# Adaptive-norm hybrid of attention and gated linear attention, then mLSTM

A Trainium2 kernel in Tile, and a series of changes to it. Each change is traced through the code, then its result is given.

The kernel processes two 128-row tiles of `x` and two of `ctx` through one hybrid block (rotary attention plus a two-direction gated linear attention) and an MLP, then an mLSTM block. Modulation rows come from `w_ada`: `modulation` builds the first shift and scale, while `row_sums` with `cols_out` or `row_out` builds the later `sc2`, `sh2` and the gate `gt1`. Dense products run on TensorE as high and low float32r parts into PSUM banks tagged `A` and `S`, with `T` for transposes and smaller products; ScalarE and VectorE evacuate them into SBUF tiles. Those tiles come from tags with fixed slot counts, for example 22 for `s4`, 4 for `f4` and 1 for `r4`. Tile derives the waits between accesses to a tile from the order in which the code reads and writes it, and reuses a slot once all accesses to its previous tile are done.

## The inputs

The reference program's inputs, by name, type and shape:

~~~text
x: float32 [1, 256, 1024]
c: float32 [1, 1024]
ctx: float32 [1, 256, 1024]
c_ctx: float32 [1024]
w_ada: float32 [1, 1024, 6144]
b_ada: float32 [1, 6144]
norm1: float32 [1, 1024]
w_in: float32 [1, 1024, 6688]
q_norm: float32 [1, 128]
k_norm: float32 [1, 128]
w_gk_fwd: float32 [1, 16, 512]
b_gk_fwd: float32 [1, 512]
w_gk_bwd: float32 [1, 16, 512]
b_gk_bwd: float32 [1, 512]
gla_norm: float32 [1, 256]
w_br_attn: float32 [1, 1024, 1024]
w_br_gla: float32 [1, 1024, 1024]
w_out: float32 [1, 1024, 1024]
norm2: float32 [1, 1024]
w_mlp1: float32 [1, 1024, 4096]
w_mlp2: float32 [1, 4096, 1024]
p_2: float32 [1, 1, 256, 256]
norm_mix_2: float32 [1, 1024]
norm_mlp_2: float32 [1, 1024]
norm_ple_2: float32 [1, 1024]
norm_final_2: float32 [1024]
mlstm_w_in_2: float32 [1, 1024, 3088]
mlstm_b_gates_2: float32 [1, 4, 4]
mlstm_head_norm_2: float32 [1, 1024]
mlstm_w_out_2: float32 [1, 1024, 1024]
pool_w_in_2: float32 [0, 1024, 1024]
pool_w_grp_2: float32 [0, 4, 256, 256]
pool_scale_2: float32 [0, 1024]
pool_w_out_2: float32 [0, 1024, 1024]
mlp_w1_2: float32 [1, 1024, 4096]
mlp_w2_2: float32 [1, 4096, 1024]
ple_w_2: float32 [1, 256, 1024]
ple_gate_w_2: float32 [1, 1024, 1024]
ple_gate_b_2: float32 [1, 1024]
~~~

## The kernel

This version passes the check below. Parts that the changes do not touch are left out, as marked.

~~~python
from contextlib import ExitStack
import numpy as np
import concourse.bass as bass
import concourse.tile as tile
from concourse import mybir
from concourse._compat import with_exitstack
F32 = mybir.dt.float32
F32R = mybir.dt.float32r
AF = mybir.ActivationFunctionType
ALU = mybir.AluOpType
AX = mybir.AxisListType
PSUM = bass.MemoryType.PSUM
P = 128
D = 1024
KT = D // P
EPS = 1e-6
NEG = -1e30
LEVELS = (64, 32, 16, 8, 4, 2, 1)
C_AK, C_GK, C_GV, C_LR, C_AQ, C_GQ, C_GO, C_GA, C_GG = 0, 512, 1024, 2048, 2080, 3104, 3616, 4640, 5664
def shape_tables():
    t = np.arange(P)
    ident = np.eye(P, dtype=np.float32)
# ... lines 23 to 48 left out
def hybrid_then_mlstm_kernel(ctx, tc, a, out):
    nc = tc.nc
    cst = ctx.enter_context(tc.tile_pool(name="cst", bufs=1))
    wp = ctx.enter_context(tc.tile_pool(name="wp", bufs=5))
    sl = ctx.enter_context(tc.tile_pool(name="sl", bufs=2))
    sm = ctx.enter_context(tc.tile_pool(name="sm", bufs=64))
    ps = ctx.enter_context(tc.tile_pool(name="ps", bufs=4, space=PSUM))
    NB = {"s4": 22, "f4": 4, "r4": 1, "s2": 8, "f2": 3, "m2": 4, "j1": 2, "raw": 3, "wh": 4, "wl": 4}
    NP = {"A": 4, "S": 2, "T": 2}
    def slab(tag, shape, name, dt=F32):
        return sl.tile(shape, dt, tag=tag, name=name, bufs=NB[tag])
    def s4(shape, name, dt=F32):
        return slab("s4", shape, name, dt)
    def f4(shape, name, dt=F32):
        return slab("f4", shape, name, dt)
    def s2(shape, name, dt=F32):
        return slab("s2", shape, name, dt)
    def r4(shape, name, dt=F32):
        return slab("r4", shape, name, dt)
    def f2(shape, name, dt=F32):
        return slab("f2", shape, name, dt)
    def m2(shape, name, dt=F32):
        return slab("m2", shape, name, dt)
    def junk(n, name):
        return slab("j1", [P, n], name, mybir.dt.bfloat16)
    def small(shape, name, dt=F32):
        return sm.tile(shape, dt, tag="sm", name=name)
    def bank(tag, name):
        return ps.tile([P, 512], F32, tag=tag, name=name, bufs=NP[tag])
# ... lines 78 to 80 left out
    ones = cst.tile([P, P], F32, name="ones")
    nc.gpsimd.memset(ones, 1.0)
    mhalf = cst.tile([P, 16], F32, name="mhalf")
    nc.gpsimd.memset(mhalf, -0.5)
    def rsqrt(dst, src, n, scale=1.0):
        w = src.shape[-1]
        v = small([P, w], "ms")
        k = 1.0 / (scale * scale)
        nc.vector.tensor_scalar(v, src, k / n, k * EPS, op0=ALU.mult, op1=ALU.add)
        nc.gpsimd.tensor_tensor(dst, v, mhalf[:, 0:w], op=ALU.pow)
    def mean_square(src, acc):
        jk = junk(src.shape[-1], "sqjunk")
        nc.scalar.activation(jk, src, AF.Square, scale=D ** -0.5, accum_out=acc)
    def rstd(a_, b_, name):
        v = small([P, 1], "ms")
        nc.vector.tensor_scalar(v, a_, b_, EPS, op0=ALU.add, op1=ALU.add)
        r = small([P, 1], name)
        nc.gpsimd.tensor_tensor(r, v, mhalf[:, 0:1], op=ALU.pow)
        return r
    def row_rstd(src, name):
        ss = small([P, 2], "ss")
        for c in range(2):
            mean_square(src[:, halfs[c]], ss[:, c:c + 1])
        return rstd(ss[:, 0:1], ss[:, 1:2], name)
    def split(h, l, src):
        nc.scalar.copy(h, src)
        nc.vector.tensor_sub(l, src, h.bitcast(F32))
    def brow(row):
        return row.partition_broadcast(P)
    def w_load(w, r0, c0, n, name):
        raw = wp.tile([P, 2, 512], F32, tag="raw", name=f"r_{name}", bufs=NB["raw"])
        dma(raw[:, :, 0:n], w[r0:r0 + 2 * P, c0:c0 + n].rearrange("(k p) f -> p k f", p=P))
        return raw
    def w_unit(w, r0, c0, n, name, slabs=False):
        raw = w_load(w, r0, c0, n, name)
        if slabs:
            wh, wl = (s4([P, 2, 512], f"{x}_{name}", F32R) for x in "hl")
        else:
            wh = wp.tile([P, 2, 512], F32R, tag="wh", name=f"h_{name}", bufs=NB["wh"])
            wl = wp.tile([P, 2, 512], F32R, tag="wl", name=f"l_{name}", bufs=NB["wl"])
        split(wh[:, :, 0:n], wl[:, :, 0:n], raw[:, :, 0:n])
        return wh, wl
    def mm3(o, lh, ll, rh, rl, start, stop):
        nc.tensor.matmul(o, lh, rh, start=start, stop=False)
        nc.tensor.matmul(o, lh, rl, start=False, stop=False)
        nc.tensor.matmul(o, ll, rh, start=False, stop=stop)
    class Act:
        def __init__(self, name, nk=KT, alloc=s4):
            self.t = [[alloc([P, min(4, nk), 256], f"{name}{x}{i}", F32R) for i in range((nk + 3) // 4)] for x in "hl"]
        def all(self, x, k):
            return self.t[x][k // 4][:, k % 4, :]
        def lhs(self, x, k, t):
            return self.t[x][k // 4][:, k % 4, t * P:t * P + P]
        def put(self, src, k0, n, t):
            s = slice(k0 % 4, k0 % 4 + n)
            h, l = (self.t[x][k0 // 4][:, s, t * P:t * P + P] for x in range(2))
            split(h, l, src)
    def tok(*acts):
        return [(A, t) for A in acts for t in range(2)]
    def dense(toks, w, c0, n, name, accs=None, r0=0, ks=range(KT), first=True, last=True, by_tile=False):
        if accs is None:
            accs = [bank("A", f"a_{name}{i}") for i in range(len(toks))]
        pairs_ = [(ks[i], ks[i + 1]) for i in range(0, len(ks), 2)]
        us = [w_unit(w, r0 + P * k0, c0, n, f"{name}{k0}") for k0, _ in pairs_]
        def go(i, u):
            A, t = toks[i]
            wh, wl = us[u]
            for j, k in enumerate(pairs_[u]):
                mm3(accs[i][:, 0:n], A.lhs(0, k, t), A.lhs(1, k, t), wh[:, j, 0:n], wl[:, j, 0:n],
                    first and k == ks[0], last and k == ks[-1])
        order = [(i, u) for u in range(len(us)) for i in range(len(toks))]
        if by_tile:
            order.sort()
        for i, u in order:
            go(i, u)
        return accs
    later = []
    def flush():
        while later:
            later.pop(0)()
    def dense_rows(A, w, c0, name, accs=None, after=None, tail=512):
        if accs is None:
            a0 = [bank("A", f"a_{name}{c}0") for c in range(2)]
# ... lines 164 to 181 left out
    def dense_t(A, w, c0, nf, name, tag="A"):
        bs = [bank(tag, f"t_{name}{i}") for i in range((nf + 1) // 2)]
        for u in range(KT // 2):
            wh, wl = w_unit(w, 2 * P * u, c0, nf * P, f"{name}{u}")
            for f in range(nf):
                o = bs[f // 2][:, (f % 2) * 256:(f % 2) * 256 + 256]
                s = slice(f * P, f * P + P)
                for j in range(2):
# ... lines 190 to 192 left out
                    nc.tensor.matmul(o, wh[:, j, s], A.all(1, k), start=False, stop=False, **kw)
                    nc.tensor.matmul(o, wl[:, j, s], A.all(0, k), start=False, stop=k == KT - 1, **kw)
        return bs
    def transposes(src, name, n=4):
        b = bank("T", f"tr_{name}")
        for j in range(n):
            nc.tensor.transpose(b[:, j * P:j * P + P], src[:, j * P:j * P + P], ident)
        return b[:, 0:n * P].rearrange("p (k t) -> p k t", k=n)
    def to_T(src, A, t, name):
        for g in range(2):
            A.put(transposes(src[:, halfs[g]], f"{name}{g}"), 4 * g, 4, t)
    w_ada, b_ada, w_in = a["w_ada"], a["b_ada"], a["w_in"]
    vst = s2([64, P], "vst")
    dma(vst, a["k_vecs"])
    base = cst.tile([P, 7 * P], F32, name="base")
# ... lines 208 to 213 left out
    def load_rows(src, name):
        ts_ = []
        for t in range(2):
            v = s4([P, D], f"{name}{t}")
            dma(v, src[t * P:t * P + P, :])
            ts_.append(v)
        return ts_
    vt_ps = bank("T", "vt_ps")
    nc.tensor.transpose(vt_ps[:, 0:64], vst, ident[0:64, 0:64])
    vT = cst.tile([P, 64], F32, name="vT")
    nc.vector.tensor_copy(vT, vt_ps[:, 0:64])
    n1T, badaT = vT[:, 16:24], vT[:, 24:40]
    en = small([P, 16], "en")
    nc.vector.tensor_scalar(en, vT[:, 0:16], -80.0, None, op0=ALU.max)
    nc.scalar.activation(en, en, AF.Exp, scale=-1.0)
    nc.vector.tensor_scalar(en, en, 1.0, None, op0=ALU.add)
    nc.vector.reciprocal(en, en)
    silu = cst.tile([P, 16], F32, name="silu")
    nc.vector.tensor_mul(silu, vT[:, 0:16], en)
    s4r = cst.tile([P, 8, 4], F32R, name="s4r")
    sv = silu.rearrange("p (v k) -> p k v", v=2)
    s4v = s4r.rearrange("p k (v s) -> p k v s", s=2)
    nc.vector.tensor_copy(s4v[:, :, :, 0], sv)
    nc.vector.tensor_sub(s4v[:, :, :, 1], sv, s4v[:, :, :, 0].bitcast(F32))
    hx, hc = Act("hx"), Act("hc")
    def normalise(rows, nm):
        for t in range(2):
            r = row_rstd(rows[t], f"rs_{nm}{t}")
            nc.vector.tensor_scalar(rows[t], rows[t], r, None, op0=ALU.mult)
    def modulation(qt):
        acc = bank("S", f"ada{qt}")
        for q in (1, 0):
            c0 = q * 1024 + qt * 256
            for u in range(2):
                src = w_ada[512 * u:512 * u + 512, c0:c0 + 256].rearrange("(k p) f -> p k f", p=P)
                o = acc[0:4, q * 256:q * 256 + 256]
                if (q + u) % 2 == 0:
                    raw = f4([P, 4, 256], f"r_ada{qt}{q}{u}")
                    dma(raw, src)
                    for j in range(4):
                        k = 4 * u + j
                        nc.tensor.matmul(o, s4r[:, k, :].bitcast(F32), raw[:, j, :], start=k == 0, stop=k == 7)
                    continue
                raw = wp.tile([P, 4, 256], F32, tag="raw", name=f"r_ada{qt}{q}{u}", bufs=NB["raw"])
                dma(raw, src)
                wh = s4([P, 4, 256], f"h_ada{qt}{q}{u}", F32R)
                wl = s4([P, 4, 256], f"l_ada{qt}{q}{u}", F32R)
                split(wh, wl, raw)
                for j in range(4):
                    k = 4 * u + j
                    nc.tensor.matmul(o, s4r[:, k, :], wh[:, j, :], start=k == 0, stop=False)
                    nc.tensor.matmul(o, s4r[:, k, :], wl[:, j, :], start=False, stop=k == 7)
        arow = s2([4, 512], f"arow{qt}")
        nc.scalar.copy(arow, acc[0:4, :])
        tb = bank("T", f"adaT{qt}")
        for j in range(4):
            nc.tensor.transpose(tb[:, 4 * j:4 * j + 4], arow[:, j * P:j * P + P], ident[0:4, 0:4])
        md = small([P, 4, 2], f"md{qt}")
        nc.vector.tensor_reduce(md, tb[:, 0:16].rearrange("p (b v s) -> p b v s", v=2, s=2), axis=AX.X, op=ALU.add)
        shift = cst.tile([P, 2, 2], F32, name=f"shift{qt}")
        scale = cst.tile([P, 2, 2], F32, name=f"scale{qt}")
        bsl = [badaT[:, q * 8 + qt * 2:q * 8 + qt * 2 + 2].unsqueeze(2).to_broadcast([P, 2, 2]) for q in range(2)]
        nc.vector.tensor_add(shift, md[:, 0:2, :], bsl[0])
        nc.vector.tensor_add(scale, md[:, 2:4, :], bsl[1])
        n1b = n1T[:, qt * 2:qt * 2 + 2].unsqueeze(2).to_broadcast([P, 2, 2])
        nc.vector.scalar_tensor_tensor(scale, scale, 1.0, n1b, op0=ALU.add, op1=ALU.mult)
        return shift, scale
    def modulated(rows, A, v, qt, md, nm):
        shift, scale = md
        b = bank("T", f"{nm}T{qt}")
        for i in range(2):
            k = 2 * qt + i
            for t in range(2):
                nc.tensor.transpose(b[:, i * 256 + t * P:i * 256 + t * P + P], rows[t][:, k * P:k * P + P], ident)
        tmp = f2([P, 2, 256], "modtmp")
        for i in range(2):
            nc.scalar.activation(tmp[:, i, :], b[:, i * 256:i * 256 + 256], AF.Identity, scale=scale[:, i, v:v + 1],
                                 bias=shift[:, i, v:v + 1])
        s = slice(2 * qt % 4, 2 * qt % 4 + 2)
        h, l = (A.t[z][qt // 2][:, s, :] for z in range(2))
        nc.vector.tensor_copy(h, tmp)
        nc.vector.tensor_sub(l, tmp, h.bitcast(F32))
    xt, all4 = tok(hx), tok(hx, hc)
    accgk = [bank("A", f"a_gk{i}") for i in range(4)]
    mds = [modulation(0)]
    xs = load_rows(a["x"], "xs")
    normalise(xs, "x")
    cs = load_rows(a["ctx"], "cs")
    normalise(cs, "c")
    mds.append(modulation(1))
    for qt in range(4):
        modulated(xs, hx, 0, qt, mds[qt], "x")
        modulated(cs, hc, 1, qt, mds[qt], "c")
        if qt < 2:
            mds.append(modulation(qt + 2))
        dense(all4, w_in, C_GK, 512, f"gk{qt}", accs=accgk, ks=(2 * qt, 2 * qt + 1), first=qt == 0, last=qt == 3)
    gk = [f4([P, 2, 512], f"gk{v}") for v in range(2)]
    with tc.high_priority():
        for i in range(4):
            nc.scalar.copy(gk[i // 2][:, i % 2, :], accgk[i])
    dma(base[:, P:], a["k_base"][:, P:])
    mats = cst.tile([P, 18, P], F32R, name="mats")
    for q in range(3):
        mraw = r4([P, 6, P], "mraw")
        dma(mraw, a["k_mats"][:, q * 768:q * 768 + 768].rearrange("p (m t) -> p m t", t=P))
        nc.scalar.copy(mats[:, q * 6:q * 6 + 6, :], mraw)
    m_f, m_b, t_f, t_b = mats[:, 0:8, :], mats[:, 8:16, :], mats[:, 16, :], mats[:, 17, :]
    onesr = cst.tile([P, P], F32R, name="onesr")
    nc.vector.tensor_copy(onesr, ones)
    masks = cst.tile([P, 7, P], mybir.dt.uint8, name="masks")
    mraw = r4([P, 7, P], "mraw")
    dma(mraw, a["k_masks"].rearrange("p (m t) -> p m t", t=P))
    nc.vector.tensor_copy(masks, mraw)
    wlr = s2([P, KT, 64], "wlr")
    nc.gpsimd.memset(wlr, 0.0)
    for d in range(2):
        dma(wlr[:, :, 32 * d:32 * d + 16], w_in[:, C_LR + 16 * d:C_LR + 16 * d + 16].rearrange("(k p) f -> p k f", p=P))
    wlrh = s2([P, KT, 64], "wlrh", F32R)
    wlrl = s2([P, KT, 64], "wlrl", F32R)
    split(wlrh, wlrl, wlr)
    wgk = s4([65, 2, 512], "wgk")
    nc.gpsimd.memset(wgk, 0.0)
    for d, (w, b) in enumerate((("w_gk_fwd", "b_gk_fwd"), ("w_gk_bwd", "b_gk_bwd"))):
        dma(wgk[32 * d:32 * d + 16, d, :], a[w])
        dma(wgk[64:65, d, :], a[b])
    lrT = s2([65, 512], "lrT")
    nc.gpsimd.memset(lrT[64:65, :], 1.0)
    lps = bank("S", "lps")
    for v, A in ((1, hc), (0, hx)):
        o = lps[0:64, v * 256:v * 256 + 256]
        for k in range(KT):
            mm3(o, wlrh[:, k, :], wlrl[:, k, :], A.all(0, k), A.all(1, k), k == 0, k == KT - 1)
        nc.scalar.copy(lrT[0:64, v * 256:v * 256 + 256], o)
    gg = [[None, None], [None, None]]
    for v in (1, 0):
        for d in range(2):
            zz = s4([P, 2, 512], f"zz{v}{d}")
            tt = s4([P, 2, 512], f"tt{v}{d}")
            for t in range(2):
                b = bank("S", f"z{v}{d}{t}")
                nc.tensor.matmul(b, lrT[:, v * 256 + t * P:v * 256 + t * P + P], wgk[:, d, :], start=True, stop=True)
                nc.vector.tensor_scalar(zz[:, t, :], b, 0.0, None, op0=ALU.min)
                nc.scalar.activation(tt[:, t, :], b, AF.Abs)
            nc.scalar.activation(tt, tt, AF.Exp, scale=-1.0)
            nc.scalar.activation(tt, tt, AF.Ln, bias=1.0)
            nc.vector.tensor_sub(zz, zz, tt)
            gg[v][d] = (s4([P, 2, 512], f"gh{v}{d}", F32R), s4([P, 2, 512], f"gl{v}{d}", F32R))
            nc.vector.tensor_copy(gg[v][d][0], zz)
            nc.vector.tensor_sub(gg[v][d][1], zz, gg[v][d][0].bitcast(F32))
    gkT = s4([P, 4, 256], "gkT")
    for t in range(2):
        nc.scalar.copy(gkT[:, :, t * P:t * P + P], transposes(gk[0][:, t, :], f"gkT{t}"))
    def decayed_keys(v, d, tiles, t, name):
        b = bank("S", f"ek_{name}")
        terms = [((t_f, t_b)[d], t)]
        if tiles == 2 and t == d:
            terms.append((onesr, 1 - t))
        n = 0
        for m, j in terms:
            for g in gg[v][d]:
                nc.tensor.matmul(b, m, g[:, j, :], start=n == 0, stop=n == 2 * len(terms) - 1)
                n += 1
        e = s2([P, 512], f"e_{name}")
        nc.scalar.activation(e, b, AF.Exp, scale=1.0 / 16)
        nc.vector.tensor_mul(e, e, gk[v][:, t, :])
        return e
    kc = [[decayed_keys(1, d, 2, t, f"c{d}{t}") for t in range(2)] for d in range(2)]
    def weighted_rows(acc, q, hf, alloc):
        c0 = 1024 * q + 512 * hf
        for k in range(KT):
            raw = alloc([P, 512], f"mr{q}{hf}{k}")
            dma(raw, w_ada[P * k:P * k + P, c0:c0 + 512])
            if k == 0:
                nc.vector.tensor_scalar(acc, raw, silu[:, k:k + 1], None, op0=ALU.mult)
            else:
                nc.vector.scalar_tensor_tensor(acc, raw, silu[:, k:k + 1], acc, op0=ALU.mult, op1=ALU.add)
    def row_sums(q, alloc, name, raws=m2):
        row = alloc([P, D], name)
        for hf in range(2):
            weighted_rows(row[:, halfs[hf]], q, hf, raws)
        return row
    def row_out(q, row, tag, raws=m2):
        for hf in range(2):
            acc = row[:, halfs[hf]]
            b = bank(tag, f"modb{q}{hf}")
            nc.tensor.matmul(b, ones, acc, start=True, stop=True)
            bb = raws([P, 512], f"bb{q}{hf}")
            dma(bb, brow(b_ada[0, 1024 * q + 512 * hf:1024 * q + 512 * hf + 512]))
            nc.vector.tensor_add(acc, b, bb)
        return row
    def cols_out(q, row, dst, tag):
        b = bank(tag, f"modc{q}")
        for j in range(8):
            nc.tensor.matmul(b[:, j:j + 1], row[:, j * P:j * P + P], ones[:, 0:1], start=True, stop=True)
        nc.vector.tensor_add(dst, b[:, 0:8], vT[:, 48 + (q - 3) * 8:56 + (q - 3) * 8])
    acc = dense(all4, w_in, C_AK, 512, "akv")
    ka = s4([P, 4, 2, P], "ka")
    va = s4([P, 4, 256], "va")
    ssk = small([P, 8], "ssk")
    with tc.high_priority():
        for i in range(4):
            nc.scalar.copy(ka[:, i, :, :], acc[i][:, 0:256].rearrange("p (h d) -> p h d", h=2))
            nc.scalar.copy(va[:, i, :], acc[i][:, 256:512])
    def rope_tables(wrow, name):
        c = s2([P, 2, P], f"rc{name}")
        s = s2([P, 2, P], f"rs{name}")
        nc.vector.tensor_mul(c, ropec, wrow.unsqueeze(1).to_broadcast([P, 2, P]))
        sv_, rv = (z.rearrange("p t (x h f) -> p t x h f", x=2, h=2) for z in (s, ropes))
        wv = wrow.rearrange("p (x h f) -> p x h f", x=2, h=2)
        for h in range(2):
            for xx in range(2):
                nc.vector.tensor_mul(sv_[:, :, xx, h, :], rv[:, :, xx, h, :],
                                     wv[:, xx, 1 - h, :].unsqueeze(1).to_broadcast([P, 2, 32]))
        return c, s
    wqk = cst.tile([P, 2, P], F32, name="wqk")
    for i, nm in enumerate(("q_norm", "k_norm")):
        dma(wqk[:, i, :], brow(a[nm][0, :]))
    def rope(dst, src, cs_, t, n, name):
        c, s = (z[:, t, :] for z in cs_)
        tmp = s2([P, n, P], f"rt{name}")
        tv, iv = (z.rearrange("p n (x h f) -> p n x h f", x=2, h=2) for z in (tmp, src))
        sv_ = s.rearrange("p (x h f) -> p x h f", x=2, h=2)
        for h in range(2):
            for xx in range(2):
                nc.vector.tensor_mul(tv[:, :, xx, h, :], iv[:, :, xx, 1 - h, :],
                                     sv_[:, xx, h, :].unsqueeze(1).to_broadcast([P, n, 32]))
        nc.vector.tensor_mul(dst, src, c.unsqueeze(1).to_broadcast([P, n, P]))
        nc.vector.tensor_add(dst, dst, tmp)
    gqT = s4([P, 4, 256], "gqT")
    for i, b in enumerate(dense_t(hx, w_in, C_GQ, 4, "gq")):
        nc.scalar.mul(gqT[:, 2 * i:2 * i + 2, :], b.rearrange("p (h t) -> p h t", h=2), P ** -0.5)
    gv = [[s4([P, D], f"gv{v}{t}") for t in range(2)] for v in range(2)]
    for c in range(2):
        acc = dense(all4, w_in, C_GV + 512 * c, 512, f"gv{c}")
        with tc.high_priority():
            for i in range(4):
                nc.scalar.copy(gv[i // 2][i % 2][:, halfs[c]], acc[i])
    def outer(keys, vals, name):
        bs = []
        for hp in range(2):
            b = bank("T", f"st_{name}{hp}")
            for h in (2 * hp, 2 * hp + 1):
                for i, (kk, vv) in enumerate(zip(keys, vals)):
                    nc.tensor.matmul(b[:, (h % 2) * 256:(h % 2) * 256 + 256], kk[:, h * P:h * P + P],
                                     vv[:, h * 256:h * 256 + 256], start=i == 0, stop=i == len(keys) - 1)
            bs.append(b)
        return bs
    S = []
    for d in range(2):
        s = s4([P, 4, 256], f"S{d}")
        for hp, b in enumerate(outer(kc[d], gv[1], f"c{d}")):
            nc.scalar.copy(s[:, 2 * hp:2 * hp + 2, :], b.rearrange("p (h e) -> p h e", h=2))
        S.append(s)
    kcs = rope_tables(wqk[:, 1, :], "k")
    rk = small([P, 8], "rk")
    for i in range(4):
        for h in range(2):
            jk = junk(P, "kj")
            nc.scalar.activation(jk, ka[:, i, h, :], AF.Square, accum_out=ssk[:, 2 * i + h:2 * i + h + 1])
    rsqrt(rk, ssk, P)
    kT = s4([P, 2, 512], "kT")
    for i in range(4):
        kn = ka[:, i, :, :]
        nc.vector.tensor_mul(kn, kn, rk[:, 2 * i:2 * i + 2].unsqueeze(2).to_broadcast([P, 2, P]))
        if i < 2:
            kr = s2([P, 2, P], f"kr{i}")
            rope(kr, kn, kcs, i, 2, f"k{i}")
            kn = kr
        else:
            nc.vector.tensor_mul(kn, kn, wqk[:, 1, :].unsqueeze(1).to_broadcast([P, 2, P]))
        nc.scalar.copy(kT[:, :, i * P:i * P + P], transposes(kn.rearrange("p h d -> p (h d)"), f"kT{i}", 2))
    ma = row_sums(4, f4, "ma")
    mb = row_sums(3, f4, "mb")
    gt1 = row_sums(2, r4, "gt1")
    sh2 = cst.tile([P, 8], F32, name="sh2")
    sc2 = cst.tile([P, 8], F32, name="sc2")
    cols_out(4, ma, sc2, "A")
    nc.vector.scalar_tensor_tensor(sc2, sc2, 1.0, vT[:, 40:48], op0=ALU.add, op1=ALU.mult)
    cols_out(3, mb, sh2, "A")
    row_out(2, gt1, "A")
    nc.vector.tensor_scalar(gt1, gt1, 0.5, None, op0=ALU.mult)
    def decays(t, q):
        out_ = []
        for d, m in enumerate((m_f, m_b)):
            xd = s4([P, 4, 256], f"X{d}_{t}{q}")
            rhs = m[:, 2 * q:2 * q + 2, :].rearrange("p m t -> p (m t)")
            for hp in range(2):
                b = bank("S", f"E{d}_{t}{q}{hp}")
                for h in (2 * hp, 2 * hp + 1):
                    o = b[:, (h % 2) * 256:(h % 2) * 256 + 256]
                    for i, g in enumerate(gg[0][d]):
                        nc.tensor.matmul(o, g[:, t, h * P:h * P + P], rhs, start=i == 0, stop=i == 1)
                nc.scalar.activation(xd[:, 2 * hp:2 * hp + 2, :], b.rearrange("p (h t) -> p h t", h=2), AF.Exp, scale=1.0 / 16)
            out_.append(xd)
        return out_
    def pairs(y_, z_, name):
        b = bank("T", f"P_{name}")
        for h in range(4):
            nc.tensor.matmul(b[:, h * P:h * P + P], y_[:, h, :], z_[:, h, :], start=True, stop=True)
        return b.rearrange("p (h t) -> p h t", h=4)
    def halves(ap, s):
        v = ap.rearrange("p h (b w s) -> p h b w s", w=2, s=s)
        return v[:, :, :, 0, :], v[:, :, :, 1, :]
    og = [s4([P, D], f"og{t}") for t in range(2)]
    ssg = small([P, 8], "ssg")
    rg = small([P, 8], "rg")
    def level(t, l, X, A):
        kT_, qT_ = gkT[:, :, t * P:t * P + P], gqT[:, :, t * P:t * P + P]
# ... lines 522 to 524 left out
        Y = s2([P, 4, P], f"Y{t}{l}")
        Z = s2([P, 4, P], f"Z{t}{l}")
# ... lines 527 to 530 left out
        nc.vector.tensor_mul(z2[1], xf[1], q2[1])
        nc.vector.copy_predicated(A, masks[:, l, :].unsqueeze(1).to_broadcast([P, 4, P]), pairs(Y, Z, f"{t}{l}"))
    def diagonal(t):
        A = s2([P, 4, P], f"A{t}")
        nc.scalar.mul(A, pairs(gkT[:, :, t * P:t * P + P], gqT[:, :, t * P:t * P + P], f"d{t}"), 2.0)
        return A
    def inter(t, Q, sf, sb):
        for hp in range(2):
            b = bank("T", f"oi{t}{hp}")
            for h in (2 * hp, 2 * hp + 1):
                o = b[:, (h % 2) * 256:(h % 2) * 256 + 256]
                nc.tensor.matmul(o, Q[0][:, h, :], sf[:, h, :], start=True, stop=False)
                nc.tensor.matmul(o, Q[1][:, h, :], sb[:, h, :], start=False, stop=True)
            nc.scalar.copy(og[t][:, halfs[hp]], b)
    def carried(d, X, dst):
        kx = decayed_keys(0, d, 1, d, f"x{d}")
        col = 2 * P - 1 if d == 0 else P
        for hp, b in enumerate(outer([kx], [gv[0][d]], f"x{d}")):
            for h in (2 * hp, 2 * hp + 1):
                nc.vector.scalar_tensor_tensor(dst[:, h, :], S[d][:, h, :], X[d][:, h, col:col + 1],
                                               b[:, (h % 2) * 256:(h % 2) * 256 + 256], op0=ALU.mult, op1=ALU.add)
    As, X3, Q3 = [], [], []
    for t in (1, 0):
        X = decays(t, 3)
        Q = []
        for d in range(2):
            Q.append(s2([P, 4, P], f"Q{d}{t}"))
            nc.vector.tensor_mul(Q[d], X[d][:, :, P:2 * P], gqT[:, :, t * P:t * P + P])
        A = diagonal(t)
# ... lines 560 to 562 left out
        if t == 1:
            sb1 = s4([P, 4, 256], "sb1")
            carried(1, X, sb1)
        else:
            inter(0, Q3[0], S[0], sb1)
            carried(0, X, S[0])
            inter(1, Q3[1], S[0], S[1])
    for t in range(2):
        for q in range(3):
            X = decays(t, q)
            for l in (2 * q, 2 * q + 1):
                level(t, l, X, As[t])
        for hp in range(2):
            b = bank("T", f"og{t}{hp}")
            for h in (2 * hp, 2 * hp + 1):
                nc.tensor.matmul(b[:, (h % 2) * 256:(h % 2) * 256 + 256], As[t][:, h, :],
                                 gv[0][t][:, h * 256:h * 256 + 256], start=True, stop=True)
            nc.vector.tensor_add(og[t][:, halfs[hp]], og[t][:, halfs[hp]], b)
            for h in (2 * hp, 2 * hp + 1):
                jk = junk(256, "ogj")
                nc.scalar.activation(jk, og[t][:, h * 256:h * 256 + 256], AF.Square, accum_out=ssg[:, 4 * t + h:4 * t + h + 1])
    rsqrt(rg, ssg, 256, 0.5)
    aq = [f4([P, 8, P], f"aq{t}") for t in range(2)]
    ssq = small([P, 16], "ssq")
    rq = small([P, 16], "rq")
    nrq = small([P, 16], "nrq")
    for c in range(2):
        acc = dense(xt, w_in, C_AQ + 512 * c, 512, f"aq{c}")
        for t in range(2):
            with tc.high_priority():
                nc.scalar.copy(aq[t][:, 4 * c:4 * c + 4, :], acc[t].rearrange("p (h d) -> p h d", h=4))
            for h in range(4 * c, 4 * c + 4):
                jk = junk(P, "qj")
                nc.scalar.activation(jk, aq[t][:, h, :], AF.Square, accum_out=ssq[:, 8 * t + h:8 * t + h + 1])
    rsqrt(rq, ssq, P, P ** -0.5)
    nc.vector.tensor_scalar(nrq, rq, -1.0, None, op0=ALU.mult)
    qcs = rope_tables(wqk[:, 0, :], "q")
    qT = [s4([P, 8, P], f"qT{t}") for t in range(2)]
    for t in range(2):
        for c in range(2):
            qr = s2([P, 4, P], f"qr{t}{c}")
            rope(qr, aq[t][:, 4 * c:4 * c + 4, :], qcs, t, 4, f"q{t}{c}")
            nc.scalar.copy(qT[t][:, 4 * c:4 * c + 4, :], transposes(qr.rearrange("p h d -> p (h d)"), f"qT{t}{c}"))
    atT = Act("at")
    for t in range(2):
        for g in range(2):
            pT = [s4([P, 2, 4, P], f"pT{t}{g}{j}") for j in range(2)]
            for h in range(4 * g, 4 * g + 4):
                i = 8 * t + h
                b = bank("S", f"s{i}")
                nc.tensor.matmul(b, qT[t][:, h, :], kT[:, g, :], start=True, stop=True)
                mx = small([P, 1], f"mx{i}")
                nc.vector.tensor_reduce(mx, b, axis=AX.X, op=ALU.max)
                nc.vector.tensor_mul(mx, mx, nrq[:, i:i + 1])
                pr = s2([P, 512], f"pr{i}")
                rs = small([P, 1], f"rs{i}")
                nc.scalar.activation(pr, b, AF.Exp, scale=rq[:, i:i + 1], bias=mx, accum_out=rs)
                nc.vector.reciprocal(rs, rs)
                nc.vector.tensor_scalar(pr, pr, rs, None, op0=ALU.mult)
                b = transposes(pr, f"pt{i}")
                for j in range(2):
                    nc.scalar.copy(pT[j][:, :, h % 4, :], b[:, 2 * j:2 * j + 2, :])
            b = bank("T", f"at{t}{g}")
            for j in range(4):
# ... lines 627 to 629 left out
    gn = cst.tile([P, 256], F32, name="gn")
    dma(gn, brow(a["gla_norm"][0, :]))
    gw = [f4([P, D], f"gw{t}") for t in range(2)]
    for c in range(2):
        acc = dense(xt, w_in, C_GO + 512 * c, 512, f"go{c}")
        for t in range(2):
            w_ = gw[t][:, halfs[c]]
            t_ = f2([P, 512], f"th_go{c}{t}")
            with tc.high_priority():
                nc.scalar.activation(t_, acc[t], AF.Tanh, scale=0.5)
                nc.vector.scalar_tensor_tensor(w_, t_, 1.0, acc[t], op0=ALU.add, op1=ALU.mult)
            wv = w_.rearrange("p (h e) -> p h e", h=2)
            nc.vector.tensor_mul(wv, wv, gn.unsqueeze(1).to_broadcast([P, 2, 256]))
    glT = Act("gl")
    for t in range(2):
        for h in range(4):
            s = slice(256 * h, 256 * h + 256)
            nc.vector.scalar_tensor_tensor(og[t][:, s], og[t][:, s], rg[:, 4 * t + h:4 * t + h + 1], gw[t][:, s],
                                           op0=ALU.mult, op1=ALU.mult)
        to_T(og[t], glT, t, f"gl{t}")
    tg = []
    for nm, c0 in (("ga", C_GA), ("gg", C_GG)):
        g_ = [f4([P, D], f"t_{nm}{t}") for t in range(2)]
        for c in range(2):
            acc = dense(xt, w_in, c0 + 512 * c, 512, f"{nm}{c}")
            with tc.high_priority():
                for t in range(2):
                    nc.scalar.activation(g_[t][:, halfs[c]], acc[t], AF.Tanh, scale=0.5)
        tg.append(g_)
    gt2 = row_sums(5, s4, "gt2")
    y = [s4([P, D], f"y{t}") for t in range(2)]
    for c in range(2):
        acc = dense(tok(atT), a["w_br_attn"], 512 * c, 512, f"ba{c}")
        for t in range(2):
            nc.vector.scalar_tensor_tensor(y[t][:, halfs[c]], tg[0][t][:, halfs[c]], 1.0, acc[t], op0=ALU.add, op1=ALU.mult)
    yT = Act("yT")
    for c in range(2):
# ... lines 667 to 674 left out
    class Norm:
        def __init__(self, name, scale, shift=None):
            self.name, self.scale, self.shift = name, scale, shift
            self.A = Act(name)
            self.ss = [small([P, 2], f"ss_{name}{t}") for t in range(2)]
        def half(self, t, c):
            mean_square(x[t][:, halfs[c]], self.ss[t][:, c:c + 1])
        def add(self, t, acc, gate):
            for c in range(2):
                add_to_x(t, c, acc[c], gate)
                self.half(t, c)
            self.finish(t)
        def finish(self, t):
            r = rstd(self.ss[t][:, 0:1], self.ss[t][:, 1:2], f"r_{self.name}{t}")
            xs_ = []
            for c in range(2):
                xn = s2([P, 512], f"xn_{self.name}{t}{c}")
                if self.shift is None:
                    nc.vector.scalar_tensor_tensor(xn, x[t][:, halfs[c]], r, self.scale[:, halfs[c]], op0=ALU.mult, op1=ALU.mult)
                else:
                    nc.vector.tensor_scalar(xn, x[t][:, halfs[c]], r, None, op0=ALU.mult)
                xs_.append(xn)
            later.append(lambda: self.transposed(t, xs_))
        def transposed(self, t, xs_):
            for c in range(2):
                b = transposes(xs_[c], f"{self.name}{t}{c}")
                if self.shift is not None:
                    tmp = f2([P, 4, P], f"xm_{self.name}{t}{c}")
                    sc_, sh_ = (z[:, 4 * c:4 * c + 4].unsqueeze(2).to_broadcast([P, 4, P]) for z in (self.scale, self.shift))
                    nc.vector.tensor_mul(tmp, b, sc_)
                    nc.vector.tensor_add(tmp, tmp, sh_)
                    b = tmp
                self.A.put(b, 4 * c, 4, t)
    def residual_dense(A, w, name, norm, gate=None):
        dense_rows(A, w, 0, name, after=lambda t, acc: norm.add(t, acc, gate))
    def add_to_x(t, c, acc, gate):
        v = x[t][:, halfs[c]]
        if gate is None:
            nc.vector.tensor_add(v, v, acc)
        else:
            z_ = f4([P, 512], "gz")
            nc.vector.tensor_mul(z_, acc, gate[:, halfs[c]])
            nc.vector.tensor_add(v, v, z_)
    def mlp(A, w1, w2, name, norm, gate=None):
        nb = 8
        def up_t(b):
            bs = dense_t(A, w1, 512 * b, 4, f"{name}u{b}", "S")
            G = Act(f"{name}g{b}", 4)
            for i in range(2):
                r_ = s2([P, 512], f"{name}r{b}{i}")
                nc.scalar.activation(r_, bs[i], AF.Relu)
                q_ = s2([P, 512], f"{name}q{b}{i}")
                nc.scalar.activation(q_, r_, AF.Square)
                s = slice(2 * i, 2 * i + 2)
                split(G.t[0][0][:, s, :], G.t[1][0][:, s, :], q_.rearrange("p (f t) -> p f t", f=2))
            return G
        def up_first():
            Gs = [Act(f"{name}g{b}", 4) for b in range(2)]
            def after(t, acc):
                for b in range(2):
                    r_ = s2([P, 512], f"{name}r{b}{t}")
                    nc.scalar.activation(r_, acc[b], AF.Relu)
                    nc.scalar.activation(r_, r_, AF.Square)
                    later.append(lambda b=b, r_=r_: Gs[b].put(transposes(r_, f"{name}g{b}{t}"), 0, 4, t))
            acc = [[bank("SA"[t], f"{name}f{b}{t}") for t in range(2)] for b in range(2)]
            dense_rows(A, w1, 0, f"{name}f", acc, after)
            return Gs
        Gs = up_first()
        accs = [[bank("A", f"{name}o{c}{t}") for t in range(2)] for c in range(2)]
        for b in range(nb):
# ... lines 745 to 756 left out
            for n, (i, c, t, u) in enumerate(order):
                wh, wl = us[i][c][u]
                G = Gs[bs[i]]
# ... lines 760 to 765 left out
                if end and n % 8 == 7:
                    norm.add(t, [accs[c][t] for c in range(2)], gate)
    def norm_row(nm, alloc=s4):
        r_ = alloc([P, D], nm)
        dma(r_, brow(a[nm][0, :]))
        return r_
# ... lines 772 to 778 left out
    gts = cst.tile([P, 2, 4, 4], F32, name="gts")
    lf = cst.tile([P, 2, 2, 4], F32, name="lf")
# ... lines 781 to 806 left out
    def m_values(t, acc):
        for c in range(2):
            nc.scalar.copy(mv[t][:, halfs[c]], acc[c])
        if t == 0:
            gates()
    dense_rows(hm, wm, 1024, "mv", after=m_values)
    tri = cst.tile([P, 2, P], F32, name="tri")
# ... lines 814 to 821 left out
    Fs = cst.tile([P, 24], F32, name="Fs")
    nc.vector.tensor_copy(Fs, fb[:, 0:24])
    F = Fs[:, 0:16].rearrange("p (t d h) -> p t d h", t=2, d=2)
    av_ = cst.tile([P, 2, 2, 4], F32, name="av_")
    nc.vector.tensor_sub(av_, gts[:, :, 0::2, :], F)
    M = cst.tile([P, 2, 2, 4], F32, name="M")
    dm, wst, mend = {}, {}, {}
    for first in (True, False):
        for d in range(2):
# ... lines 831 to 840 left out
            if first:
# ... lines 842 to 845 left out
                w_ = cst.tile([P, 4], F32, name=f"wst{d}")
# ... lines 847 to 849 left out
                me = cst.tile([P, 4], F32, name=f"mend{d}")
# ... lines 851 to 857 left out
    gd = cst.tile([P, 2, 2, 4], F32, name="gd")
# ... lines 859 to 861 left out
    wi = cst.tile([P, 2, 4], F32, name="wi")
# ... lines 863 to 865 left out
    def qk_T(c0, name, sc):
        o = s4([P, 4, 256], name)
        for i, b in enumerate(dense_t(hm, wm, c0, 4, name)):
            nc.scalar.mul(o[:, 2 * i:2 * i + 2, :], b.rearrange("p (h t) -> p h t", h=2), sc)
        return o
# ... lines 871 to 873 left out
    for d in range(2):
# ... lines 875 to 886 left out
        n_ = cst.tile([P, 4], F32, name=f"nst{d}")
# ... lines 888 to 954 left out
    def gated(t, acc):
        for c in range(2):
            t_ = s2([P, 512], f"mth{c}{t}")
            nc.scalar.activation(t_, acc[c], AF.Tanh, scale=0.5)
            v = hr[t][:, halfs[c]]
            nc.vector.scalar_tensor_tensor(v, t_, 1.0, v, op0=ALU.add, op1=ALU.mult)
        later.append(lambda: to_T(hr[t], hT2, t, f"hh{t}"))
# ... lines 962 to 1005 left out
_INS = ['x', 'c', 'ctx', 'c_ctx', 'w_ada', 'b_ada', 'norm1', 'w_in', 'q_norm', 'k_norm', 'w_gk_fwd', 'b_gk_fwd',
# ... lines 1007 to 1009 left out
_VECTORS = ('c', 'c_ctx', 'b_ada', 'norm1', 'q_norm', 'k_norm', 'b_gk_fwd', 'b_gk_bwd', 'gla_norm', 'norm2',
            'norm_mix_2', 'norm_mlp_2', 'norm_ple_2', 'norm_final_2', 'mlstm_b_gates_2', 'mlstm_head_norm_2',
            'ple_gate_b_2')
def host_arrays(inputs):
    arrays = {}
    for name in _INS:
        v = np.asarray(inputs[name])
        v = v.reshape(1, -1) if name in _VECTORS else v.reshape(v.shape[-2:])
        arrays[name] = np.ascontiguousarray(v)
    b = arrays["b_ada"]
    vecs = (arrays["c"], arrays["c_ctx"], arrays["norm1"], b[:, 0:2048], arrays["norm2"], b[:, 3072:5120])
    arrays["k_vecs"] = np.concatenate([v.reshape(-1, P) for v in vecs])
    arrays["k_base"], arrays["k_mats"], arrays["k_masks"] = shape_tables()
    return arrays
def kernel(**inputs):
# ... lines 1025 to 1028 left out
    for name, v in host_arrays(inputs).items():
        arrays[f"in_{name}_dram"] = v
        aps[name] = nc.dram_tensor(f"in_{name}_dram", v.shape, mybir.dt.from_np(v.dtype), kind="ExternalInput").ap()
    out = nc.dram_tensor("out_0_dram", (256, D), F32, kind="ExternalOutput").ap()
# ... lines 1033 to 1037 left out
~~~

## The check

Each version is built for the chip and then run in the instruction-level simulator with its race detector on. The run must end, and the outputs must be finite and agree with the reference within bounds. A version can fail by a data race (a PSUM bank conflict among them), a semaphore race, a deadlock, NaN or inf, wrong values, a read of memory that it has not written, or a refusal by the build. The simulator fills memory that was never written with NaN and refuses most reads of bytes that still belong to an earlier tile. Tile gives a tile its slot at its first write; tiles of one tag take their slots in the order in which the code first writes them, while other ready work may be reordered; a deadlock over slots is found when the kernel is built.

## Change 1, to the kernel above

~~~diff
--- before.py
+++ after.py
@@ -254,10 +254,10 @@
                         k = 4 * u + j
                         nc.tensor.matmul(o, s4r[:, k, :].bitcast(F32), raw[:, j, :], start=k == 0, stop=k == 7)
                     continue
-                raw = wp.tile([P, 4, 256], F32, tag="raw", name=f"r_ada{qt}{q}{u}", bufs=NB["raw"])
+                raw = f4([P, 4, 256], f"r_ada{qt}{q}{u}")
                 dma(raw, src)
-                wh = s4([P, 4, 256], f"h_ada{qt}{q}{u}", F32R)
-                wl = s4([P, 4, 256], f"l_ada{qt}{q}{u}", F32R)
+                wh = wp.tile([P, 4, 256], F32R, tag="wh", name=f"h_ada{qt}{q}{u}", bufs=NB["wh"])
+                wl = wp.tile([P, 4, 256], F32R, tag="wl", name=f"l_ada{qt}{q}{u}", bufs=NB["wl"])
                 split(wh, wl, raw)
                 for j in range(4):
                     k = 4 * u + j
@@ -352,11 +352,10 @@
             for t in range(2):
                 b = bank("S", f"z{v}{d}{t}")
                 nc.tensor.matmul(b, lrT[:, v * 256 + t * P:v * 256 + t * P + P], wgk[:, d, :], start=True, stop=True)
-                nc.vector.tensor_scalar(zz[:, t, :], b, 0.0, None, op0=ALU.min)
                 nc.scalar.activation(tt[:, t, :], b, AF.Abs)
-            nc.scalar.activation(tt, tt, AF.Exp, scale=-1.0)
-            nc.scalar.activation(tt, tt, AF.Ln, bias=1.0)
-            nc.vector.tensor_sub(zz, zz, tt)
+                nc.scalar.activation(tt[:, t, :], tt[:, t, :], AF.Exp, scale=-1.0)
+                nc.scalar.activation(tt[:, t, :], tt[:, t, :], AF.Ln, bias=1.0)
+                nc.vector.scalar_tensor_tensor(zz[:, t, :], b, 0.0, tt[:, t, :], op0=ALU.min, op1=ALU.subtract)
             gg[v][d] = (s4([P, 2, 512], f"gh{v}{d}", F32R), s4([P, 2, 512], f"gl{v}{d}", F32R))
             nc.vector.tensor_copy(gg[v][d][0], zz)
             nc.vector.tensor_sub(gg[v][d][1], zz, gg[v][d][0].bitcast(F32))
@@ -603,6 +602,11 @@
             qr = s2([P, 4, P], f"qr{t}{c}")
             rope(qr, aq[t][:, 4 * c:4 * c + 4, :], qcs, t, 4, f"q{t}{c}")
             nc.scalar.copy(qT[t][:, 4 * c:4 * c + 4, :], transposes(qr.rearrange("p h d -> p (h d)"), f"qT{t}{c}"))
+    cols_out(4, ma, sc2, "S")
+    nc.vector.scalar_tensor_tensor(sc2, sc2, 1.0, vT[:, 40:48], op0=ALU.add, op1=ALU.mult)
+    cols_out(3, mb, sh2, "S")
+    row_out(2, gt1, "S")
+    nc.vector.tensor_scalar(gt1, gt1, 0.5, None, op0=ALU.mult)
     atT = Act("at")
     for t in range(2):
         for g in range(2):
~~~

The change moves `modulation`'s split path to `f4`, `wh` and `wl` buffers, fuses the gate arithmetic per row tile, and adds the `cols_out`/`row_out` block after the `qT` loop while the earlier block stays. Two things are to be checked: whether the four `f4` slots cover `ma` and `mb` beside `aq`, and whether `gt1` holds unreduced partial sums at every `row_out` call.

In `modulation` every raw load now takes an `f4` slot, and each raw is last read by `split` or by its own matmuls, above the line that allocates `gk`. The next printed requests on the tag are two `gk`, `ma`, `mb`, then two `aq`. The first four fill the 4 slots. The last printed reader of `gk` is `decayed_keys` inside `carried`, above `aq`, so `aq` inherits the `gk` slots and `ma` and `mb` stay intact. The repeated `cols_out` calls overwrite `sc2` and `sh2` from unchanged rows.

`row_out(2, gt1, "A")` multiplies by `ones`. A matmul is `lhsT.T @ rhs` (the Trainium skill, "TensorE: Matmul & The Clock Gate"), so every partition receives the sum over 128 partitions. `nc.vector.tensor_add(acc, b, bb)` writes sum plus bias, call it g, back into `gt1`, and the next line halves it to g/2.

The added `row_out(2, gt1, "S")` reads that finished row. It sums 128 equal copies to 64g, adds the bias β again, and the halving leaves 32g + β/2 where g/2 belongs.

Verdict: it gives wrong values.

Result: the version gave wrong values.

~~~text
output 0 (1, 256, 1024): relative error 1.241e+00 (under 2e-2 is asked for); farthest at (0, 125, 277): 12.800872802734375 for 1.7505229711532593
~~~

## Change 2, to the kernel above

~~~diff
--- before.py
+++ after.py
@@ -487,6 +487,35 @@
     gt1 = row_sums(2, r4, "gt1")
     sh2 = cst.tile([P, 8], F32, name="sh2")
     sc2 = cst.tile([P, 8], F32, name="sc2")
+    S = []
+    for d in range(2):
+        s = s4([P, 4, 256], f"S{d}")
+        for hp, b in enumerate(outer(kc[d], gv[1], f"c{d}")):
+            nc.scalar.copy(s[:, 2 * hp:2 * hp + 2, :], b.rearrange("p (h e) -> p h e", h=2))
+        S.append(s)
+    kcs = rope_tables(wqk[:, 1, :], "k")
+    rk = small([P, 8], "rk")
+    for i in range(4):
+        for h in range(2):
+            jk = junk(P, "kj")
+            nc.scalar.activation(jk, ka[:, i, h, :], AF.Square, accum_out=ssk[:, 2 * i + h:2 * i + h + 1])
+    rsqrt(rk, ssk, P)
+    kT = s4([P, 2, 512], "kT")
+    for i in range(4):
+        kn = ka[:, i, :, :]
+        nc.vector.tensor_mul(kn, kn, rk[:, 2 * i:2 * i + 2].unsqueeze(2).to_broadcast([P, 2, P]))
+        if i < 2:
+            kr = s2([P, 2, P], f"kr{i}")
+            rope(kr, kn, kcs, i, 2, f"k{i}")
+            kn = kr
+        else:
+            nc.vector.tensor_mul(kn, kn, wqk[:, 1, :].unsqueeze(1).to_broadcast([P, 2, P]))
+        nc.scalar.copy(kT[:, :, i * P:i * P + P], transposes(kn.rearrange("p h d -> p (h d)"), f"kT{i}", 2))
+    ma = row_sums(4, f4, "ma")
+    mb = row_sums(3, f4, "mb")
+    gt1 = row_sums(2, r4, "gt1")
+    sh2 = cst.tile([P, 8], F32, name="sh2")
+    sc2 = cst.tile([P, 8], F32, name="sc2")
     cols_out(4, ma, sc2, "A")
     nc.vector.scalar_tensor_tensor(sc2, sc2, 1.0, vT[:, 40:48], op0=ALU.add, op1=ALU.mult)
     cols_out(3, mb, sh2, "A")
~~~

The change inserts, before the first `cols_out`, another copy of the code that builds `S`, `kcs`, `rk`, `kT`, `ma`, `mb`, `gt1`, `sh2` and `sc2`. Two things are to be checked: whether `ka` holds un-normalised, unweighted keys each time `ssk` and `kT` are computed from it, and whether the single `r4` slot is free when the later `gt1` is first written.

Each pass writes `ka` in place: `kn = ka[:, i, :, :]` is a view, and `nc.vector.tensor_mul(kn, kn, rk[...]...)` leaves the normalised key k in it. For `i < 2`, `rope` puts its result in `kr`, so those tiles still hold k; a second normalisation divides by an rms near 1. For `i` of 2 and 3 the `else` line also multiplies `ka` by the weight w, `wqk[:, 1, :]`, loaded from `k_norm`.

The second pass therefore squares k·w into `ssk`, and `rk` becomes 1/rms(k·w). Tiles 2 and 3 are divided by that rms and weighted again, so the second `kT` holds k·w²/rms(k·w) in columns 256 to 511, where k·w belongs. The score matmuls read this second `kT`.

The single `r4` slot is no obstacle. The first `gt1` is touched only by its own `row_sums`; `row_out(2, gt1, "A")` names the second. The slot is released after the first accumulation, and the second starts with a plain write at `k == 0`. The context keys carry the error into attention.

Verdict: it gives wrong values.

Result: the version gave wrong values.

~~~text
output 0 (1, 256, 1024): relative error 7.254e-02 (under 2e-2 is asked for); farthest at (0, 19, 513): 0.886908233165741 for -1.4071751832962036
~~~

## Change 3, to the kernel above

~~~diff
--- before.py
+++ after.py
@@ -487,11 +487,6 @@
     gt1 = row_sums(2, r4, "gt1")
     sh2 = cst.tile([P, 8], F32, name="sh2")
     sc2 = cst.tile([P, 8], F32, name="sc2")
-    cols_out(4, ma, sc2, "A")
-    nc.vector.scalar_tensor_tensor(sc2, sc2, 1.0, vT[:, 40:48], op0=ALU.add, op1=ALU.mult)
-    cols_out(3, mb, sh2, "A")
-    row_out(2, gt1, "A")
-    nc.vector.tensor_scalar(gt1, gt1, 0.5, None, op0=ALU.mult)
     def decays(t, q):
         out_ = []
         for d, m in enumerate((m_f, m_b)):
@@ -603,6 +598,11 @@
             qr = s2([P, 4, P], f"qr{t}{c}")
             rope(qr, aq[t][:, 4 * c:4 * c + 4, :], qcs, t, 4, f"q{t}{c}")
             nc.scalar.copy(qT[t][:, 4 * c:4 * c + 4, :], transposes(qr.rearrange("p h d -> p (h d)"), f"qT{t}{c}"))
+    cols_out(4, ma, sc2, "S")
+    nc.vector.scalar_tensor_tensor(sc2, sc2, 1.0, vT[:, 40:48], op0=ALU.add, op1=ALU.mult)
+    cols_out(3, mb, sh2, "S")
+    row_out(2, gt1, "S")
+    nc.vector.tensor_scalar(gt1, gt1, 0.5, None, op0=ALU.mult)
     atT = Act("at")
     for t in range(2):
         for g in range(2):
~~~

The change moves the `cols_out` and `row_out` block that finishes `sc2`, `sh2` and `gt1` to after the `qT` loop and switches its PSUM tag from `A` to `S`. Two things are to be checked: whether the four `f4` slots can hold `ma` and `mb` until then beside `gk` and `aq`, and whether `sc2`, `sh2` and `gt1` are finished before their first readers.

The printed `f4` requests from `gk` to `gw` are two `gk`, `ma`, `mb`, two `aq`, then two `gw`, against 4 slots. `gk`, `ma` and `mb` fill all four. The last printed reads of `gk` are in `decayed_keys`, called with `v` equal to 0 from `carried`, above the line that allocates `aq`. The two `aq` tiles thus take the `gk` slots, while `ma` and `mb` keep theirs until the moved `cols_out` calls. Those calls precede `gw`, so nothing they need waits on a later `f4` tile.

The block asks for four `S` banks, two from `cols_out` and two from `row_out`, against 2 slots; each is read by one `tensor_add` straight after its matmuls and then released. `gt1` meets a single `row_out`, which reduces raw partial sums, and a single halving.

Scale, shift and gate are consumed in `Norm.transposed` and `add_to_x`, both defined below the moved block. Their reads are traced after its writes to `sc2`, `sh2` and `gt1`, so Tile's read-after-write tracking makes them wait for the finished values.

Verdict: it passes the check.

Result: the version passed the check.

## Change 4, on top of change 3

~~~diff
--- before.py
+++ after.py
@@ -247,7 +247,7 @@
             for u in range(2):
                 src = w_ada[512 * u:512 * u + 512, c0:c0 + 256].rearrange("(k p) f -> p k f", p=P)
                 o = acc[0:4, q * 256:q * 256 + 256]
-                if (q + u) % 2 == 0:
+                if (q + u) % 2 == 0 and qt < 3:
                     raw = f4([P, 4, 256], f"r_ada{qt}{q}{u}")
                     dma(raw, src)
                     for j in range(4):
@@ -295,18 +295,27 @@
         nc.vector.tensor_sub(l, tmp, h.bitcast(F32))
     xt, all4 = tok(hx), tok(hx, hc)
     accgk = [bank("A", f"a_gk{i}") for i in range(4)]
-    mds = [modulation(0)]
+    mds = [None] * 4
     xs = load_rows(a["x"], "xs")
     normalise(xs, "x")
+    mds[0] = modulation(0)
     cs = load_rows(a["ctx"], "cs")
     normalise(cs, "c")
-    mds.append(modulation(1))
-    for qt in range(4):
-        modulated(xs, hx, 0, qt, mds[qt], "x")
-        modulated(cs, hc, 1, qt, mds[qt], "c")
-        if qt < 2:
-            mds.append(modulation(qt + 2))
-        dense(all4, w_in, C_GK, 512, f"gk{qt}", accs=accgk, ks=(2 * qt, 2 * qt + 1), first=qt == 0, last=qt == 3)
+    modulated(xs, hx, 0, 0, mds[0], "x")
+    modulated(cs, hc, 1, 0, mds[0], "c")
+    mds[1] = modulation(1)
+    dense(all4, w_in, C_GK, 512, "gk0", accs=accgk, ks=(0, 1), first=True, last=False)
+    modulated(xs, hx, 0, 1, mds[1], "x")
+    modulated(cs, hc, 1, 1, mds[1], "c")
+    mds[2] = modulation(2)
+    dense(all4, w_in, C_GK, 512, "gk1", accs=accgk, ks=(2, 3), first=False, last=False)
+    modulated(xs, hx, 0, 2, mds[2], "x")
+    modulated(cs, hc, 1, 2, mds[2], "c")
+    mds[3] = modulation(3)
+    dense(all4, w_in, C_GK, 512, "gk2", accs=accgk, ks=(4, 5), first=False, last=False)
+    modulated(xs, hx, 0, 3, mds[3], "x")
+    modulated(cs, hc, 1, 3, mds[3], "c")
+    dense(all4, w_in, C_GK, 512, "gk3", accs=accgk, ks=(6, 7), first=False, last=True)
     gk = [f4([P, 2, 512], f"gk{v}") for v in range(2)]
     with tc.high_priority():
         for i in range(4):
@@ -487,6 +496,11 @@
     gt1 = row_sums(2, r4, "gt1")
     sh2 = cst.tile([P, 8], F32, name="sh2")
     sc2 = cst.tile([P, 8], F32, name="sc2")
+    cols_out(4, ma, sc2, "A")
+    nc.vector.scalar_tensor_tensor(sc2, sc2, 1.0, vT[:, 40:48], op0=ALU.add, op1=ALU.mult)
+    cols_out(3, mb, sh2, "A")
+    row_out(2, gt1, "A")
+    nc.vector.tensor_scalar(gt1, gt1, 0.5, None, op0=ALU.mult)
     def decays(t, q):
         out_ = []
         for d, m in enumerate((m_f, m_b)):
~~~

The change sends every `modulation(3)` load through the split path, unrolls and reorders the modulation loop, and adds an early `cols_out`/`row_out` block beside the later one. Two things are to be checked: whether each `row_out` call finds in `gt1` partial sums not yet reduced or halved, and whether the `s4` slots hold the added `h_ada`/`l_ada` pairs beside `xs`, `cs`, `hx` and `hc`.

The added block calls `row_out(2, gt1, "A")`. Its matmul with `ones` sums the 128 partial rows into every partition, `nc.vector.tensor_add(acc, b, bb)` stores sum plus bias, g, in `gt1` itself, and the next line halves it to g/2. The version it starts from already has `row_out(2, gt1, "S")` below the `qT` loop, and that call stays. It reads the same tile after the halving, by Tile's dependency tracking. Its matmul sums 128 equal copies of g/2 to 64g, the bias β is added again, and the last halving leaves 32g + β/2 instead of g/2.

On `s4`, `xs` and `cs` hold two tiles each and `hx` and `hc` four each, 12 of 22. `modulation(3)` now asks for four `h_ada`/`l_ada` pairs, 8 tiles, which makes 20. Pairs of earlier quarters are released by their own matmuls, which read only `s4r` and the pair and wait on no later `s4` tile. The slots suffice, so the pipeline completes with a gate row inflated about 64 times.

Verdict: it gives wrong values.

Result: the version gave wrong values.

~~~text
output 0 (1, 256, 1024): relative error 1.241e+00 (under 2e-2 is asked for); farthest at (0, 125, 277): 12.800873756408691 for 1.7505229711532593
~~~

## Change 5, to the kernel above

~~~diff
--- before.py
+++ after.py
@@ -487,6 +487,35 @@
     gt1 = row_sums(2, r4, "gt1")
     sh2 = cst.tile([P, 8], F32, name="sh2")
     sc2 = cst.tile([P, 8], F32, name="sc2")
+    S = []
+    for d in range(2):
+        s = s4([P, 4, 256], f"S{d}")
+        for hp, b in enumerate(outer(kc[d], gv[1], f"c{d}")):
+            nc.scalar.copy(s[:, 2 * hp:2 * hp + 2, :], b.rearrange("p (h e) -> p h e", h=2))
+        S.append(s)
+    kcs = rope_tables(wqk[:, 1, :], "k")
+    rk = small([P, 8], "rk")
+    for i in range(4):
+        for h in range(2):
+            jk = junk(P, "kj")
+            nc.scalar.activation(jk, ka[:, i, h, :], AF.Square, accum_out=ssk[:, 2 * i + h:2 * i + h + 1])
+    rsqrt(rk, ssk, P)
+    kT = s4([P, 2, 512], "kT")
+    for i in range(4):
+        kn = ka[:, i, :, :]
+        nc.vector.tensor_mul(kn, kn, rk[:, 2 * i:2 * i + 2].unsqueeze(2).to_broadcast([P, 2, P]))
+        if i < 2:
+            kr = s2([P, 2, P], f"kr{i}")
+            rope(kr, kn, kcs, i, 2, f"k{i}")
+            kn = kr
+        else:
+            nc.vector.tensor_mul(kn, kn, wqk[:, 1, :].unsqueeze(1).to_broadcast([P, 2, P]))
+        nc.scalar.copy(kT[:, :, i * P:i * P + P], transposes(kn.rearrange("p h d -> p (h d)"), f"kT{i}", 2))
+    ma = row_sums(4, f4, "ma")
+    mb = row_sums(3, f4, "mb")
+    gt1 = row_sums(2, r4, "gt1")
+    sh2 = cst.tile([P, 8], F32, name="sh2")
+    sc2 = cst.tile([P, 8], F32, name="sc2")
     cols_out(4, ma, sc2, "A")
     nc.vector.scalar_tensor_tensor(sc2, sc2, 1.0, vT[:, 40:48], op0=ALU.add, op1=ALU.mult)
     cols_out(3, mb, sh2, "A")
@@ -603,6 +632,11 @@
             qr = s2([P, 4, P], f"qr{t}{c}")
             rope(qr, aq[t][:, 4 * c:4 * c + 4, :], qcs, t, 4, f"q{t}{c}")
             nc.scalar.copy(qT[t][:, 4 * c:4 * c + 4, :], transposes(qr.rearrange("p h d -> p (h d)"), f"qT{t}{c}"))
+    cols_out(4, ma, sc2, "S")
+    nc.vector.scalar_tensor_tensor(sc2, sc2, 1.0, vT[:, 40:48], op0=ALU.add, op1=ALU.mult)
+    cols_out(3, mb, sh2, "S")
+    row_out(2, gt1, "S")
+    nc.vector.tensor_scalar(gt1, gt1, 0.5, None, op0=ALU.mult)
     atT = Act("at")
     for t in range(2):
         for g in range(2):
~~~

The change inserts another copy of the code from `S` through `sc2`'s allocation, and a further `cols_out`/`row_out` block after the `qT` loop, keeping the existing ones. Two things are to be checked: whether `gt1` holds unreduced, unhalved partial sums at each `row_out` call, and whether `ka` holds un-normalised, unweighted keys at each pass that computes `ssk` and `kT`.

The name `gt1` is rebound by the inserted copy, so the kept block and the block after the `qT` loop both work on the second `gt1`. `row_out(2, gt1, "A")` finds raw partial sums; after `nc.vector.tensor_add(acc, b, bb)` and the halving, every partition holds g/2, with g the reduced row plus bias β. `row_out(2, gt1, "S")` then multiplies that by `ones`: 128 equal copies add to 64g, β is added again, and the halving leaves 32g + β/2.

`ka` is also altered in place. The first pass normalises all four tiles, and its `else` line multiplies tiles 2 and 3 by `wqk[:, 1, :]`. The second pass computes `ssk` from those weighted keys, renormalises and weights them again, so `kT` columns 256 to 511 carry the weight squared over a new rms.

Neither fault stops execution, so both reach the final comparison. The key fault reweights channels of context keys that are renormalised and pass through a softmax. The gate row is about 64 times too large, and that dominates the mismatch.

Verdict: it gives wrong values.

Result: the version gave wrong values.

~~~text
output 0 (1, 256, 1024): relative error 1.241e+00 (under 2e-2 is asked for); farthest at (0, 125, 277): 12.800898551940918 for 1.7505229711532593
~~~

## Change 6, to the kernel above

~~~diff
--- before.py
+++ after.py
@@ -247,7 +247,7 @@
             for u in range(2):
                 src = w_ada[512 * u:512 * u + 512, c0:c0 + 256].rearrange("(k p) f -> p k f", p=P)
                 o = acc[0:4, q * 256:q * 256 + 256]
-                if (q + u) % 2 == 0:
+                if (q + u) % 2 == 0 and qt < 3:
                     raw = f4([P, 4, 256], f"r_ada{qt}{q}{u}")
                     dma(raw, src)
                     for j in range(4):
@@ -352,11 +352,10 @@
             for t in range(2):
                 b = bank("S", f"z{v}{d}{t}")
                 nc.tensor.matmul(b, lrT[:, v * 256 + t * P:v * 256 + t * P + P], wgk[:, d, :], start=True, stop=True)
-                nc.vector.tensor_scalar(zz[:, t, :], b, 0.0, None, op0=ALU.min)
                 nc.scalar.activation(tt[:, t, :], b, AF.Abs)
-            nc.scalar.activation(tt, tt, AF.Exp, scale=-1.0)
-            nc.scalar.activation(tt, tt, AF.Ln, bias=1.0)
-            nc.vector.tensor_sub(zz, zz, tt)
+                nc.scalar.activation(tt[:, t, :], tt[:, t, :], AF.Exp, scale=-1.0)
+                nc.scalar.activation(tt[:, t, :], tt[:, t, :], AF.Ln, bias=1.0)
+                nc.vector.scalar_tensor_tensor(zz[:, t, :], b, 0.0, tt[:, t, :], op0=ALU.min, op1=ALU.subtract)
             gg[v][d] = (s4([P, 2, 512], f"gh{v}{d}", F32R), s4([P, 2, 512], f"gl{v}{d}", F32R))
             nc.vector.tensor_copy(gg[v][d][0], zz)
             nc.vector.tensor_sub(gg[v][d][1], zz, gg[v][d][0].bitcast(F32))
@@ -487,6 +486,35 @@
     gt1 = row_sums(2, r4, "gt1")
     sh2 = cst.tile([P, 8], F32, name="sh2")
     sc2 = cst.tile([P, 8], F32, name="sc2")
+    S = []
+    for d in range(2):
+        s = s4([P, 4, 256], f"S{d}")
+        for hp, b in enumerate(outer(kc[d], gv[1], f"c{d}")):
+            nc.scalar.copy(s[:, 2 * hp:2 * hp + 2, :], b.rearrange("p (h e) -> p h e", h=2))
+        S.append(s)
+    kcs = rope_tables(wqk[:, 1, :], "k")
+    rk = small([P, 8], "rk")
+    for i in range(4):
+        for h in range(2):
+            jk = junk(P, "kj")
+            nc.scalar.activation(jk, ka[:, i, h, :], AF.Square, accum_out=ssk[:, 2 * i + h:2 * i + h + 1])
+    rsqrt(rk, ssk, P)
+    kT = s4([P, 2, 512], "kT")
+    for i in range(4):
+        kn = ka[:, i, :, :]
+        nc.vector.tensor_mul(kn, kn, rk[:, 2 * i:2 * i + 2].unsqueeze(2).to_broadcast([P, 2, P]))
+        if i < 2:
+            kr = s2([P, 2, P], f"kr{i}")
+            rope(kr, kn, kcs, i, 2, f"k{i}")
+            kn = kr
+        else:
+            nc.vector.tensor_mul(kn, kn, wqk[:, 1, :].unsqueeze(1).to_broadcast([P, 2, P]))
+        nc.scalar.copy(kT[:, :, i * P:i * P + P], transposes(kn.rearrange("p h d -> p (h d)"), f"kT{i}", 2))
+    ma = row_sums(4, f4, "ma")
+    mb = row_sums(3, f4, "mb")
+    gt1 = row_sums(2, r4, "gt1")
+    sh2 = cst.tile([P, 8], F32, name="sh2")
+    sc2 = cst.tile([P, 8], F32, name="sc2")
     cols_out(4, ma, sc2, "A")
     nc.vector.scalar_tensor_tensor(sc2, sc2, 1.0, vT[:, 40:48], op0=ALU.add, op1=ALU.mult)
     cols_out(3, mb, sh2, "A")
@@ -598,14 +626,16 @@
     nc.vector.tensor_scalar(nrq, rq, -1.0, None, op0=ALU.mult)
     qcs = rope_tables(wqk[:, 0, :], "q")
     qT = [s4([P, 8, P], f"qT{t}") for t in range(2)]
-    for t in range(2):
-        for c in range(2):
-            qr = s2([P, 4, P], f"qr{t}{c}")
-            rope(qr, aq[t][:, 4 * c:4 * c + 4, :], qcs, t, 4, f"q{t}{c}")
-            nc.scalar.copy(qT[t][:, 4 * c:4 * c + 4, :], transposes(qr.rearrange("p h d -> p (h d)"), f"qT{t}{c}"))
+    def query(t, c):
+        qr = s2([P, 4, P], f"qr{t}{c}")
+        rope(qr, aq[t][:, 4 * c:4 * c + 4, :], qcs, t, 4, f"q{t}{c}")
+        nc.scalar.copy(qT[t][:, 4 * c:4 * c + 4, :], transposes(qr.rearrange("p h d -> p (h d)"), f"qT{t}{c}"))
     atT = Act("at")
+    query(0, 0)
     for t in range(2):
         for g in range(2):
+            if (t, g) != (1, 1):
+                query(*((0, 1), (1, 0), (1, 1))[2 * t + g])
             pT = [s4([P, 2, 4, P], f"pT{t}{g}{j}") for j in range(2)]
             for h in range(4 * g, 4 * g + 4):
                 i = 8 * t + h
~~~

The change splits all `modulation(3)` loads, fuses the gate arithmetic, inserts another copy of the code from `S` through `sc2`'s allocation, and interleaves the `qT` work with attention through `query`. Two things are to be checked: whether each `query` call writes its `qT` heads before the score matmuls read them, and whether `ka` holds un-normalised, unweighted keys at each pass computing `kT`.

`query(t, c)` writes heads `4 * c` to `4 * c + 3` of `qT[t]`, and the score matmuls of pass `(t, g)` read heads `4 * g` to `4 * g + 3`, so pass `(t, g)` needs `query(t, g)`. `query(0, 0)` stands before the loop. Index `2 * t + g` issues `query(0, 1)` in pass (0, 0), `query(1, 0)` in (0, 1) and `query(1, 1)` in (1, 0). Each of the four is traced before its reader, and Tile orders read after write.

`ka` is another matter. `kn` is a view of it, and the first pass normalises it in place to k. Tiles 0 and 1 stop there, because `rope` writes `kr`, and normalising them again changes almost nothing. Tiles 2 and 3 are also multiplied in place by w, `wqk[:, 1, :]`.

The inserted pass then forms `ssk` from k·w, scales by 1/rms(k·w) and applies w again. The new `kT` holds k·w²/rms(k·w) in columns 256 to 511 instead of k·w, and attention reads that `kT`.

Verdict: it gives wrong values.

Result: the version gave wrong values.

~~~text
output 0 (1, 256, 1024): relative error 7.254e-02 (under 2e-2 is asked for); farthest at (0, 19, 513): 0.8869081735610962 for -1.4071751832962036
~~~
